# A change to a kernel

A Trainium2 kernel in Tile. Each change is traced through the code before it is run; then its result is given, and at the end why.

## The inputs

From the reference program:

~~~python
D_MODEL = 1024
BATCH = 1
SEQ = 512
DEPTH = 1
N_MEM = 256
D_MIX = D_MODEL
HEAD_DIM = 64
RET_WIDTH = D_MIX // 2
RWKV_WIDTH = D_MIX - RET_WIDTH
RET_HEADS = RET_WIDTH // HEAD_DIM
RWKV_HEADS = RWKV_WIDTH // HEAD_DIM
RET_CHUNK = 128
ROPE_BASE = 10000.0
DECAY_LORA = 64
AAA_LORA = 64
GATE_LORA = 160
RET_PROJ = 4 * RET_WIDTH
RWKV_PROJ = 3 * RWKV_WIDTH + DECAY_LORA + AAA_LORA + GATE_LORA
D_IN_PROJ = RET_PROJ + RWKV_PROJ
XATTN_HEADS = 4
XATTN_HEAD_DIM = D_MODEL // XATTN_HEADS
D_FF = 4 * D_MODEL
RMS_EPS = 1e-6
GN_EPS_RET = 1e-5
GN_EPS_RWKV = 64e-5
N_MIXERS = 4
N_HEADS_TOTAL = D_MODEL // HEAD_DIM
HPM = N_HEADS_TOTAL // N_MIXERS
GW = HPM * HEAD_DIM
MIX_WIDTH = GW * N_MIXERS
DIFF_QK_DIM = HEAD_DIM // 2
D_FF_2 = 2816
CONV_WIDTH = 3
NUM_BUCKETS = 32
MAX_EXACT = NUM_BUCKETS // 2
MAX_DISTANCE = 128
N_BIAS_HEADS = 2 * HPM
Q_BLOCK = 128
CMP_LEN = 32
CMP_STRIDE = 16
SEL_LEN = 64
N_SEL = 16
WINDOW = 512
FORCED_SCORE = 1.0e4
NEG = -1.0e30
EPS = 1e-6
def setup_inputs(seed=0):
    out = dict(first_inputs(seed))
    for name, value in second_inputs(seed + 1).items():
        if name != "x":
            out[name + "_2"] = value
    return out
def setup_inputs(seed=0):
    import zlib
    import numpy as np
    out = dict(_drawn_inputs(seed))
    spreads = {}
    factors = {'ret_gn_w': 2.909,
     'ret_gn_b': 6.914,
     'rwkv_w_up': 8.0,
     'rwkv_a0': 3.73,
     'rwkv_a_up': 3.728,
     'rwkv_k_k': 3.344,
     'rwkv_k_a': 2.977,
     'rwkv_gn_w': 3.242,
     'rwkv_gn_b': 8.0,
     'norm_xattn': 8.0,
     'norm_mem': 7.541,
     'norm_mix_g_2': 8.0,
     'norm_ffn_g_2': 8.0,
     'diff_qnorm_g_2': 8.0,
     'diff_knorm_g_2': 8.0,
     'diff_lambda_2': 24.256,
     'diff_subln_g_2': 41.865,
     'fox_qnorm_g_2': 8.0,
     'fox_knorm_g_2': 8.0,
     'fox_b_f_2': 36.571,
     'nsa_qnorm_g_2': 8.0,
     'nsa_knorm_g_2': 8.0,
     'ffn_conv_b_2': 23.691,
     'nsa_pe_2': 3.518}
    for name, (base, spread) in spreads.items():
        noise = np.random.default_rng([zlib.crc32(name.encode()), seed]).standard_normal(out[name].shape)
        drawn = base * np.exp(spread * noise) if base else spread * noise
        out[name] = __import__('jax').numpy.asarray(drawn.astype(out[name].dtype))
    for name, factor in factors.items():
        out[name] = (out[name] * factor).astype(out[name].dtype)
    return out
~~~

## The kernel

This version passes the check below. Parts that the changes do not touch are left out, as marked.

~~~python
import itertools
import math
from contextlib import ExitStack
import numpy as np
import concourse.bass as bass
import concourse.tile as tile
from concourse import mybir
F32 = mybir.dt.float32
F32R = mybir.dt.float32r
I32 = mybir.dt.int32
AF = mybir.ActivationFunctionType
OP = mybir.AluOpType
AX = mybir.AxisListType
PSUM = bass.MemoryType.PSUM
DRAM = bass.MemoryType.DRAM
S = 512
D = 1024
NT = 4
KT = 8
MEM = 256
FF = 4096
FF2 = 2816
EPS = 1e-6
LNEXP, SILU, SIGM = "natural_log_exp_and_others", "silu_and_others", "sigmoid_and_others"
SETS = {AF.Ln: (LNEXP,), AF.Exp: (LNEXP,), AF.Silu: (SILU,), AF.Sin: (SILU,), AF.Sigmoid: (SIGM,), AF.Tanh: (SIGM, SILU)}
NE = 10
PEND = 1
FI = (0, 1, 3, 4, 9, 12, 15, 17, 19, 22, 23, 24, 25, 27, 30, 32)
LA = 2
RAW2 = 1
MID = 2
ADB = 2
ADQ = "scalar"
# ... lines 34 to 40 stand in the diff
BP = (0, 1, 2, 3)
KAPPA = math.exp(-0.5)
OFFS = 32.0 * KAPPA
SH_PERM = np.concatenate([np.arange(64) + 64 * h for j in range(4) for h in (2 * j + 1, 2 * j)])
def _cols(v):
    v = np.asarray(v).reshape(-1)
    n = -(-v.size // 128)
    out = np.zeros(n * 128, v.dtype)
    out[:v.size] = v
    return out.reshape(n, 128).T
def _rows(a):
    a = np.asarray(a)
    out = np.zeros((128, a.shape[1]), a.dtype)
    out[:a.shape[0]] = a
    return out
def _bucket(dist):
    n = np.maximum(dist, 0)
    f = np.float32
    large = 16 + (np.log(np.maximum(n, 1).astype(f) / f(16)) / f(math.log(128 / 16)) * f(16)).astype(np.int32)
    return np.where(n < 16, n, np.minimum(large, 31))
def _tables(x):
    f = np.float32
    sh = SH_PERM
    half = np.arange(128) // 64
    s, t = np.arange(128)[:, None], np.arange(128)[None]
    tm = {"norm_mix": _cols(x["norm_mix"])}
    t0, tr, t1, t2, tb = {}, {}, {}, {}, {}
    t0["ident"] = np.eye(128, dtype=f)
    t0["ones"] = np.ones((128, 128), f)
    t0["omean"] = np.full((128, 128), 1.0 / D, f)
    t0["bones"] = (half[:, None] == half[None]).astype(f)
    t0["sel32"] = np.tile(np.eye(32, dtype=f), (4, 1))
    for n in ("norm_mem", "norm_xattn", "norm_mlp", "norm_final", "norm_mix_g_2", "norm_ffn_g_2", "ada_b_2", "c_2"):
        t0[n] = _cols(x[n])
    t0["bmean"] = (t0["bones"] / 64.0).astype(f)
    t1["bswap"] = (half[:, None] != half[None]).astype(f)
    t1["heads"] = np.concatenate([(s % 64 < t)[:, :64], (s % 64 <= t)[:, :64]], axis=1).astype(f)
    tr["causal"] = (s <= t).astype(f)
    t1["reset"] = np.broadcast_to((np.arange(520) % 65 > 0).astype(f), (128, 520))
    log_g = np.log(1.0 - 2.0 ** (-5.0 - np.arange(8, dtype=np.float64)))
    i = np.arange(128, dtype=np.float64)
    gq, gc = np.zeros((128, 4, 128)), np.zeros((128, 4))
    for h in range(8):
# ... lines 84 to 109 left out
    t2["bmean32"] = ((quarter[:, None] == quarter[None]) / 32.0).astype(f)
    d = s - np.arange(512)[None] + 384
    t2["neg"] = np.where(d < 0, f(-1e30), f(0))
    t2["negs"] = np.where(d <= 0, f(-1e30), f(0))
# ... lines 114 to 118 left out
    t2["nsel"] = _rows(nsel.reshape(4, 512))
    t2["cvalid"] = (np.arange(128)[:, None] >= 31).astype(f)
    rep = lambda v, n: np.tile(np.asarray(v).reshape(-1), n)[:, None]
    t2["dq"], t2["dk"] = rep(x["diff_qnorm_g_2"], 4), rep(x["diff_knorm_g_2"], 4)
    t2["sub"] = rep(x["diff_subln_g_2"], 2)
    t2["fq"], t2["fk"] = rep(x["fox_qnorm_g_2"], 2), rep(x["fox_knorm_g_2"], 2)
    t2["nq"] = rep(x["nsa_qnorm_g_2"], 2)
    nk = np.asarray(x["nsa_knorm_g_2"])[0]
    t2["nkc"] = rep(nk[0], 2)
    t2["nsw"] = np.concatenate([nk[1], nk[2]])[:, None]
    t2["bf"] = _cols(x["fox_b_f_2"])
    t2["lam"] = np.broadcast_to(np.asarray(x["diff_lambda_2"]).reshape(1, 128), (128, 128))
    tb["rel"] = _rows(np.asarray(x["rel_bias_2"]))
    t2["pe"] = np.asarray(x["nsa_pe_2"])[0].transpose(0, 2, 1).reshape(128, 32)
    cw = np.asarray(x["ffn_conv_w_2"])[0]
    for i in range(3):
        t2[f"cw{i}"] = _cols(cw[i])
    t2["cb"] = _cols(x["ffn_conv_b_2"])
    return t0, tr, t1, t2, tb, tm
# ... lines 138 to 144 left out
    def add(w, cols, rows=None):
# ... lines 146 to 214 left out
class _Program:
# ... lines 216 to 219 left out
        self.wp = pool("wp", bufs=2)
# ... lines 221 to 242 left out
        return self.tc.tile_pool(name="ps", bufs=1, space=PSUM, reuse_waits="tile")
    def bank(self, tag):
        return self.ps.tile([128, 512], F32, tag=tag, bufs=self.pbufs[tag], name=tag)
    def mmps(self):
        return self.bank("mm")
    def axps(self):
        return self.bank("ax")
    def act(self, out, in_, func=AF.Copy, **k):
        want = SETS.get(func)
        if want is None:
            return self.nc.scalar.activation(out=out, in_=in_, func=func, **k)
        if self.aset not in want:
            self.aset = want[0]
            load = self.nc.scalar.preload_act_table_set(self.aset).ins
            for x in self.aseg:
                self.after(load, x)
            self.aload, self.aseg = load, []
        i = self.nc.scalar.activation(out=out, in_=in_, func=func, **k)
        self.after(i.ins, self.aload)
        self.aseg.append(i.ins)
        return i
# ... lines 264 to 266 left out
    def tt(self, out, a, b, op, eng=None):
        return (eng or self.nc.vector).tensor_tensor(out, a, b, op=op)
# ... lines 269 to 274 left out
    def mm(self, out, lhsT, rhs, start, stop, **k):
        return self.nc.tensor.matmul(out, lhsT, rhs, start=start, stop=stop, **k)
# ... lines 277 to 279 left out
    def split(self, hi, lo, src):
        self.act(hi, src)
        self.tt(lo, src, hi.bitcast(F32), OP.subtract)
    def half(self, src, n, i):
        t = self.wp.tile([128, 1024], F32, tag="wraw", bufs=2, name="wraw")[:, :n]
# ... lines 285 to 292 left out
    def fetch(self, nk, ncol, between=None):
# ... lines 294 to 297 left out
        hi, lo = [self.wp.tile([128, 2048], F32R, tag=t, name=t)[:, :n] for t in ("whi", "wlo")]
        for i in range(2):
            r, s = self.half(src, n // 2, i)
            for z in range(2 if between else 1):
# ... lines 302 to 305 left out
                self.split(hi[:, d], lo[:, d], r[:, c])
# ... lines 307 to 369 left out
    def gemm_n(self, acts, evac, nt=NT, kmajor=False, tag="mm"):
        nk, ncol, hi, lo = self.chunk()
        ah, al = acts
        tok = lambda t: slice(128 * t, 128 * t + 128)
        if kmajor:
            ps = [self.axps()[:, :ncol] for _ in range(nt)]
            for k in range(nk):
                for t, o in enumerate(ps):
                    self.mm3(o, ah(k)[:, tok(t)], al(k)[:, tok(t)], hi[:, k], lo[:, k], k == 0, k == nk - 1)
# ... lines 379 to 383 left out
        for g in range(0, nt, 2):
            ps = self.bank(tag)
            for i in range(2):
                t = tok(g + i)
# ... lines 388 to 408 left out
    def first_norm(self, GA, p1, pr, xp):
        nc = self.nc
        x = p1.tile([128, 4128], F32, tag="lo16", name="xin")[:, :KT * S].rearrange("p (k s) -> p k s", s=S)
# ... lines 412 to 423 left out
        for k in range(KT):
# ... lines 425 to 436 left out
        def finish():
# ... lines 438 to 441 left out
            for k in range(KT):
                self.stt(x[:, k], x[:, k], g[:, k:k + 1], r, OP.mult, OP.mult)
            for k in range(KT):
                self.split(h[0][:, k], h[1][:, k], x[:, k])
# ... lines 446 to 493 left out
    def ret_half(self, u, acts, rt, tabs, rc=None, finish=None, drain=None):
        nc, c = self.nc, self.c
        cosd, sins = tabs
        qN = rt.tile([128, NT, 256], F32, tag="qN", name="qN")
        kN = rt.tile([128, NT, 256], F32, tag="kN", name="kN")
        vN = rt.tile([128, NT, 256], F32, tag="vN", name="vN")
        sg = rt.tile([128, 2, S], F32, tag="sg", name="sg")
        def rope(dst, scale):
            def evac(t0, n, ps):
                t = slice(t0, t0 + n)
                p4 = ps.rearrange("p i (h e) -> p i h e", e=64)
                t1 = rt.tile([128, 2, 4, 64], F32, tag="rope1", bufs=2, name="rope1")[:, :n]
                t2 = rt.tile([128, 2, 4, 2, 32], F32, tag="rope2", bufs=2, name="rope2")[:, :n]
                cs = cosd[:, t].rearrange("p i z e -> p i (z e)").unsqueeze(2).broadcast_to([128, n, 4, 64])
                self.tt(t1, p4, cs, OP.mult)
                for z in range(2):
                    sn = sins[:, t, z].unsqueeze(2).broadcast_to([128, n, 4, 32])
                    src = ps.rearrange("p i (h z e) -> p i h z e", z=2, e=32)[:, :, :, 1 - z]
                    self.tt(t2[:, :, :, z], src, sn, OP.mult)
                o = dst[:, t].rearrange("p i (h e) -> p i h e", e=64)
                t2f = t2.rearrange("p i h z e -> p i h (z e)")
# ... lines 515 to 520 left out
        def ev_v(t0, n, ps):
            if rc is None:
                self.act(vN[:, t0:t0 + n], ps)
                return
            for i in range(n):
                self.act(vN[:, t0 + i], ps[:, i], AF.Copy, scale=rc[:, t0 + i:t0 + i + 1])
# ... lines 527 to 545 left out
        for t in range(3):
            for j in range(2):
                for h in range(2):
                    f = slice(128 * j + 64 * h, 128 * j + 64 * h + 64)
                    self.mm(kv[64 * h:64 * h + 64, t, j], kN[:, t, f], vN[:, t, f], True, True)
        R = rt.tile([128, 3, 2, 64], F32, tag="R", name="R")
        gc = c["gc"][:, 2 * u:2 * u + 2].unsqueeze(2).broadcast_to([128, 2, 64])
        self.tt(R[:, 0], kv[:, 0], gc, OP.mult)
        for t in (1, 2):
            self.tt(R[:, t], R[:, t - 1], kv[:, t], OP.add)
            self.tt(R[:, t], R[:, t], gc, OP.mult)
        for j in range(2):
            jj = 2 * u + j
            f = slice(128 * j, 128 * j + 128)
            qT = rt.tile([128, S], F32, tag="qT", bufs=2, name="qT")
            kT = rt.tile([128, S], F32, tag="kT", bufs=2, name="kT")
# ... lines 562 to 570 left out
            sT = rt.tile([128, 2, NT, 128], F32, tag="sT", bufs=1, name="sT")
            for h in range(2):
                r = slice(64 * h, 64 * h + 64)
                sp = self.axps().rearrange("p (t i) -> p t i", t=NT)
                for t in range(NT):
                    tok = slice(128 * t, 128 * t + 128)
                    self.mm(sp[:, t], kT[r, tok], qT[r, tok], True, True)
# ... lines 578 to 580 left out
            for t in range(NT):
                tok = slice(128 * t, 128 * t + 128)
                for h in range(2):
                    r = slice(64 * h, 64 * h + 64)
                    self.mm(yp[r, tok], vN[:, t, 128 * j + 64 * h:128 * j + 64 * h + 64], sT[:, h, t], True, t == 0)
                    if t:
                        self.mm(yp[r, tok], R[r, t - 1, j], qT[r, tok], False, True)
            y = rt.tile([128, S], F32, tag="y", bufs=2, name="y")
            self.act(y, yp)
            z = self.group_norm(rt, y, 1e-5, self.hgw[:, jj:jj + 1], self.p["ret_gn_b"][:, jj:jj + 1])
# ... lines 591 to 594 left out
        p1 = self.p1
# ... lines 596 to 605 left out
    def t2(self, name):
        return self.rw.tile([128, S], F32, tag="t2", bufs=self.n2, name=name)
    def tv(self, name):
        return self.rw.tile([128, S], F32, tag="tv", bufs=4, name=name)
    def t4(self, name):
        return self.rw.tile([128, 2 * S], F32, tag="t4", bufs=self.n4, name=name)
# ... lines 612 to 616 left out
    def rwkv(self, acts, GA, p1, pers, rw):
        self.p1, self.rw, self.pers = p1, rw, pers
        self.n2, self.n4 = N2, N4
# ... lines 620 to 624 left out
        def early():
            o = p1.tile([128, 4128], F32, tag="lo16", name="xo")[:, :KT * S].rearrange("p (k s) -> p k s", s=S)
# ... lines 627 to 631 left out
            for k in range(4):
                self.split(y[0][:, k], y[1][:, k], raw[k // 2][:, k % 2 * S:(k % 2 + 1) * S])
# ... lines 634 to 639 left out
        for op in ORDER.split():
# ... lines 641 to 655 left out
        for k in range(4):
            self.split(y[0][:, 4 + k], y[1][:, 4 + k], yw[k])
        return y, o, [self.gemm_t(self.acts_of(y), None, base=4 * i, ks=[4, 5, 6, 7], kmajor=True, tag=t) for i, t in enumerate(HOLD)]
    def rwkv_lora(self, acts):
        nc, p, p1 = self.nc, self.p, self.p1
# ... lines 661 to 671 left out
        both = p1.tile([128, 4128], F32, tag="lo16", name="sgwa")
# ... lines 673 to 695 left out
    def rwkv_a(self, j, acts, lo, vs):
        nc, c, p, p1 = self.nc, self.c, self.p, self.p1
        sgw, aa = lo[0][:, j], lo[1][:, j]
        col = slice(j, j + 1)
        r, k = self.t2("r"), self.t2("k")
        self.gemm_t(acts, lambda m, ps: self.shift(r if m == 0 else k, ps, "mu_r" if m == 0 else "mu_k", j))
        if j % 2 == 0:
            for m in range(2):
                vs[j + m] = self.tv("v")
            self.gemm_t(acts, lambda m, ps: self.shift(vs[j + m], ps, "mu_v", j + m))
        v = vs[j]
        yield
        flat = sgw.rearrange("p c i -> p (c i)")
        nc.vector.tensor_tensor_scan(flat, c["reset"], flat, 0.0, OP.mult, OP.add)
        Pt = self.rw.tile([128, 8, 65], F32, tag="Pt", name="Pt")
        self.act(Pt, sgw, AF.Exp, scale=-KAPPA, bias=self.const(OFFS))
        Q = sgw[:, :, 1:]
        ch = lambda t: t.rearrange("p (c i) -> p c i", i=64)
        self.act(Q, Q, AF.Exp, scale=KAPPA, bias=self.const(-OFFS))
        pc = p1.tile([128, 8], F32, name=f"pc{j}")
        self.ts(pc, Pt[:, :, 64], math.exp(-OFFS))
        sq = self.t2("sq")
        self.act(sq, k, AF.Square, scale=p["k_k"][:, col])
        ss = self.axps()
        self.mm(ss, c["bones"], sq, True, True)
        rn = sq
        self.ts(rn, ss, 1e-24, None, OP.max)
        self.act(rn, rn, AF.Ln, scale=2.0 ** 30)
        self.act(rn, rn, AF.Exp, scale=-0.5, bias=self.const(15.0 * math.log(2.0)))
        kk = self.t2("kk")
        self.tt(kk, rn, rn, OP.mult)
        self.stt(kk, ss, 1e-24, kk, OP.max, OP.mult)
        self.stt(rn, kk, 3.0, rn, OP.subtract, OP.mult)
        self.stt(kk, k, self.hkk[:, col], rn, OP.mult, OP.mult)
        ar = self.t4("ar").rearrange("p (w s) -> p w s", w=2)
        at, rt = ar[:, 0], ar[:, 1]
        self.tt(ch(at), ch(kk), Pt[:, :, 0:64], OP.mult)
        kb = self.t4("kb")
        kh, bh = [bass.AP(kb.tensor, kb.offset + 64 * w, [list(kb.ap[0]), [256, NT], [192 - 128 * w, 2], [1, 64]])
                  for w in range(2)]
        cz = lambda t: t.rearrange("p (t z) i -> p t z i", z=2)
        self.stt(kk, kk, -1.0, aa, OP.mult, OP.mult)
        self.tt(bh, cz(ch(kk)), cz(Q), OP.mult)
        kp = self.t2("kp")
        self.ts(kp, aa, p["k_a"][:, col], self.omu["k_a"][:, col])
        self.tt(kp, k, kp, OP.mult)
        self.tt(ch(rt), ch(r), Pt[:, :, 1:65], OP.mult)
        yb = self.t4("yb").rearrange("p (b s) -> p b s", s=S)
        self.stt(yb[:, 1], r, p["r_k"][:, col], kp, OP.mult, OP.mult)
        self.tt(kh, cz(ch(kp)), cz(Q), OP.mult)
        yield
        bo = self.axps()
        self.mm(bo, c["bswap"], yb[:, 1], True, True)
        self.tt(yb[:, 1], v, bo, OP.mult)
        R = self.pers.tile([128, NT, 4, 64], F32, name=f"R{j}")
        bN = self.pers.tile([128, NT, 128], F32, name=f"bN{j}")
        to = self.pers.tile([128, 8, 32], F32, name=f"to{j}")
        kN = self.t2("kN").rearrange("p (t f) -> p t f", t=NT)
        vN = self.t2("vN").rearrange("p (t f) -> p t f", t=NT)
        swap = lambda z: slice(64 - 64 * z, 128 - 64 * z)
        same = lambda z: slice(64 * z, 64 * z + 64)
        def trans(src, dst):
            ps = self.axps().rearrange("p (t f) -> p t f", t=NT)
            for t in range(NT):
                self.tr(ps[:, t], src(t))
            dst(ps)
        tok = lambda x: (lambda t: x[:, 128 * t:128 * t + 128])
        hm = self.rw.tile([128, 16, 2, 64], F32, tag="hm", name="hm")
        self.heads_mm(kb, ar, hm)
        tb, qk = [hm[:, :, w].rearrange("p (u z) i -> p u z i", z=2) for w in range(2)]
        for z in range(2):
            for b in range(2):
                q = slice(64 - 64 * z + 32 * b, 96 - 64 * z + 32 * b)
                nc.sync.dma_start(self.tsc[j, :, 2 * z + b].rearrange("u s t -> s u t"),
                                  tb[q, :, z, 32 * b:32 * b + 32])
            self.act(to[64 * z:64 * z + 32], tb[64 - 64 * z:96 - 64 * z, :, z, 32:64])
        trans(tok(v), lambda ps: self.act(vN, ps))
        gv = self.axps().rearrange("p (t f) -> p t f", t=NT)
        for t in range(NT):
            for h in range(2):
                for z in range(2):
                    self.mm(gv[same(z), t, 64 * h:64 * h + 64], tb[same(z), 4 * h + t, z],
                            vN[same(z), t, 64 - 64 * h:128 - 64 * h], True, True)
        self.act(R[:, :, 1:3].rearrange("p t z e -> p t (z e)"), gv)
        trans(tok(at), lambda ps: self.act(
            R.rearrange("p t z e -> p t (z e)")[:, :, 0:256].rearrange("p t (z e) -> p t z e", e=64)[:, :, 0:4:3],
            ps.rearrange("p t (z e) -> p t z e", e=64)))
        for z in range(2):
            def place(ps, z=z):
                self.act(bN[same(z)], ps[swap(z)])
                self.act(kN[same(z)], ps[same(z)])
            trans(lambda t, z=z: kb[:, 256 * t + 128 * z:256 * t + 128 * z + 128], place)
        h2 = self.pers.tile([128, 2, NT, 64], F32, name=f"h2{j}")
        for z in range(2):
            ps = self.axps()[:, :256].rearrange("p (t e) -> p t e", t=NT)
            w = slice(64 * z, 64 * z + 64)
            for t in range(NT):
                for h in range(2):
                    self.mm(ps[64 * h:64 * h + 64, t], kN[w, t, 64 * h:64 * h + 64],
                            vN[w, t, 64 - 64 * h:128 - 64 * h], True, True)
            self.act(h2[:, z], ps)
        yq = [self.axps()[:, :256].rearrange("p (t i) -> p t i", t=NT) for z in range(2)]
        for t in range(NT):
            for h in range(2):
                for z in range(2):
                    self.mm(yq[z][swap(h), t], vN[same(z), t, 64 - 64 * h:128 - 64 * h], qk[same(z), 4 * h + t, z], True, True)
        for z in range(2):
            self.act(cz(ch(yb[:, 0]))[:, :, z], yq[z])
        nc.sync.dma_start(self.rts[j], rt)
        for z in range(2):
            nc.sync.dma_start(self.qbs[j, same(z)], qk[swap(z), :, z])
        nc.sync.dma_start(self.ybs[j], yb)
        yield dict(R=R, bN=bN, h2=h2, pc=pc, to=to)
    def rwkv_b(self, j):
        nc = self.nc
        U = self.rw.tile([128, 2 * S], F32, tag="U", bufs=NU, name="U").rearrange("p (s t) -> p s t", s=32)
        N = self.rw.tile([128, 8, 32], F32, tag="subN", name="subN")
        src = self.tsc[j].rearrange("u b s t -> (u b) (s t)")
        for q in range(4):
            r = slice(32 * q, 32 * q + 32)
            nc.gpsimd.dma_start(U[r].rearrange("p s t -> p (s t)"), src)
        nc.gpsimd.memset(N, 0.0)
        for q in range(4):
            r = slice(32 * q, 32 * q + 32)
            nc.gpsimd.memset(N[r].rearrange("p c t -> p (c t)")[:, q:256:36], 1.0)
        for s in range(31):
            n, w = s // 4 + 1, 31 - s
            v = self.rw.tile([128, 256], F32, tag="subt", bufs=2, name="subt")[:, :n * w]
            v = v.rearrange("p (c t) -> p c t", t=w)
            eng = nc.gpsimd if j in BP else nc.vector
            self.tt(v, N[:, 0:n, s:s + 1].broadcast_to([128, n, w]),
                    U[:, s:s + 1, s + 1:32].broadcast_to([128, n, w]), OP.mult, eng)
            o = N[:, 0:n, s + 1:32]
            self.tt(o, o, v, OP.add, eng)
        dst = self.nsc[j].rearrange("u b (c q) t -> q (u b) c t", q=4)
        for q in range(4):
            nc.gpsimd.dma_start(dst[q], N[32 * q:32 * q + 32])
    def rwkv_c(self, j, st, gl, yw):
# ... lines 834 to 843 stand in the diff
        Wf = W.rearrange("p t z e -> p t (z e)")
        def blocks(M, src, dst, fin):
            for g in range(2):
                ps = self.axps().rearrange("p (t f) -> p t f", t=2)
                for t in range(2):
                    for h in range(2):
                        for z in range(2):
                            q = slice(64 * z + src, 64 * z + src + 32)
                            self.mm(ps[64 * z + dst:64 * z + dst + 32, t, 128 * h:128 * h + 128],
                                    M[q, 4 * h + 2 * g + t], Wf[q, 2 * g + t, 128 * h:128 * h + 128], True, True)
                for z in range(2):
                    q = slice(64 * z + dst, 64 * z + dst + 32)
                    fin(z, Wf[q, 2 * g:2 * g + 2], ps[q])
        def copy(z, o, ps):
            if z:
                nc.vector.tensor_copy(o, ps)
            else:
                self.act(o, ps)
        blocks(D, 0, 0, copy)
        yield 1
        blocks(to, 0, 32, lambda z, o, ps: self.tt(o, o, ps, OP.add))
        yield 1
        blocks(D, 32, 32, copy)
        yield 1
        FT = self.t2("FT").rearrange("p (z t e) -> p z t e", z=2, t=NT)
        Hs = self.t2("Hs").rearrange("p (z t e) -> p z t e", z=2, t=NT)
        pcv = pc.rearrange("p (t z) -> p z t", z=2)
        id2 = c["id2"].unsqueeze(1).broadcast_to([128, NT, 64])
        for z in range(2):
            w = slice(64 * z, 64 * z + 64)
            pf = self.axps()[:, :256].rearrange("p (t e) -> p t e", t=NT)
            for t in range(NT):
                for h in range(2):
                    self.mm(pf[64 * h:64 * h + 64, t], W[w, t, 3 * h], bN[w, t, 64 * h:64 * h + 64], True, True)
            self.tt(FT[:, z], pf, id2, OP.add)
            ph = self.axps()[:, :256].rearrange("p (t e) -> p t e", t=NT)
            for t in range(NT):
                for h in range(2):
                    self.mm(ph[64 * h:64 * h + 64, t], bN[w, t, 64 * h:64 * h + 64], W[w, t, 1 + h], True, True)
# ... lines 883 to 900 stand in the diff
        for n in range(1, 8):
            t, z = divmod(n - 1, 2)
            if n == 1:
                nc.vector.tensor_copy(Sx[:, 1], Hs[:, 0, 0])
            else:
                ps = self.axps()
                for h in range(2):
                    r = slice(64 * h, 64 * h + 64)
                    self.mm(ps[r, :64], FT[r, z, t], Sx[r, n - 1], True, True)
                self.stt(Sx[:, n], ps[:, :64], pc[:, n - 1:n], Hs[:, z, t], OP.mult, OP.add)
            for h in range(2):
                r = slice(64 * h, 64 * h + 64)
                self.mm(yi[64 - 64 * h:128 - 64 * h, 64 * n:64 * n + 64], Sx[r, n], rt[r, 64 * n:64 * n + 64], True, True)
            yield 1
        y = yb[:, 0]
        self.tt(y[:, 64:], y[:, 64:], yi[:, 64:], OP.add)
        z = self.group_norm(None, y, 64e-5, self.hgw[:, j:j + 1], p["rwkv_gn_b"][:, j:j + 1], self.t2)
        self.tt(z, z, yb[:, 1], OP.add)
        pg = self.axps()
        f = slice(128 * j, 128 * j + 128)
        self.mm(pg, p["gup0"][:, f], gl[0], True, False)
        self.mm(pg, p["gup1"][:, f], gl[1], False, True)
        yw[j] = self.tv("yw")
        self.tt(yw[j], z, pg, OP.mult)
    def mem_kv(self, GA):
        nc = self.nc
        x = self.rw.tile([128, KT, MEM], F32, name="mx")
        nc.scalar.dma_start(x, self.a["memT"].rearrange("p (k s) -> p k s", s=MEM))
        yield
        acc, sq, y, r = [t[:, z * MEM:(z + 1) * MEM] for t in (self.t2("macc"), self.t2("mr")) for z in range(2)]
        for k in range(KT):
            self.act(sq if k else acc, x[:, k], AF.Square)
            if k:
                self.tt(acc, acc, sq, OP.add)
        ss = self.mmps()[:, :MEM]
        self.mm(ss, self.c["omean"], acc, True, True)
        get = dict(rs_y=y, r=r)
        self.nrsqrt(None, ss, EPS, "r", n=MEM, alloc=get.__getitem__)
        g = self.halved(self.p1, self.p["norm_mem"], "gmem")
        for k in range(KT):
            self.stt(x[:, k], x[:, k], g[:, k:k + 1], r, OP.mult, OP.mult)
        yield
        t = GA.tile([128, 2, KT, MEM], F32R, tag="GAh", name="memh")
        f = GA.tile([128, 2, KT, MEM], F32, tag="GAl", name="memf")
        hh, hl, fh, fl = t[:, 0], t[:, 1], f[:, 0], f[:, 1]
        for k in range(KT):
            self.split(hh[:, k], hl[:, k], x[:, k])
        acts = ((lambda k: hh[:, k]), (lambda k: hl[:, k]))
        yield
        def ev_k(m, ps):
            t = fl[:, m]
            self.act(t, ps)
            nc.sync.dma_start(self.kvs[:, m * MEM:(m + 1) * MEM], t)
        for i in range(4):
            self.gemm_t(acts, ev_k, n=MEM, base=2 * i)
            yield
        vv = self.kvs[:, KT * MEM:].rearrange("p (t e) -> p t e", t=2)
        for i in range(4):
            def ev_v(g, n, ps):
                t = fh[:, 2 * i:2 * i + 2]
                self.act(t, ps)
                nc.sync.dma_start(vv[:, :, 256 * i:256 * i + 256], t)
            self.gemm_n(acts, ev_v, nt=2)
            yield
    def acts_of(self, t):
        h, l = t
        return (lambda k: h[:, k]), (lambda k: l[:, k])
    def pair(self, pool, tag):
        return tuple(pool.tile([128, KT, S], F32R, tag=tag + z, name=tag + z) for z in "hl")
    def sumsq(self, pool, acc, k, src, scale=None, tag="sq", eng=None):
        kw = {} if scale is None else dict(scale=scale)
        if k == 0:
            self.act(acc, src, AF.Square, **kw)
        else:
            sq = pool.tile([128, S], F32, tag=tag, bufs=2, name=tag)
            self.act(sq, src, AF.Square, **kw)
            self.tt(acc, acc, sq, OP.add, eng or self.nc.gpsimd)
    def split_scaled(self, hi, lo, src, scale):
        self.act(hi, src, AF.Copy, scale=scale)
        self.stt(lo, src, scale, hi.bitcast(F32), OP.mult, OP.subtract)
    def out_proj(self, GB, xp, y, o, X, drain):
        h = self.pair(GB, "GB")
        acc = xp.tile([128, S], F32, tag="acc", bufs=2, name="acc")
        def ev(m, ps):
            x = X[:, m]
            self.tt(x, o[:, m], ps, OP.add)
            self.sumsq(xp, acc, m, x)
            self.split_scaled(h[0][:, m], h[1][:, m], x, self.p["norm_xattn"][:, m:m + 1])
        for d in drain:
            d(ev)
        return h, acc
    def xattn(self, GA, GB, GC, xp, qp, X, h, acc):
        nc, c = self.nc, self.c
        kv = tuple(GC.tile([128, 4096], F32R, tag="GC" + z, name="GC" + z) for z in "hl")
        def reload(i):
            for z, raw in enumerate(self.halves(self.kvs[:, 2048 * i:2048 * i + 2048])):
                g = slice(2048 * i + 1024 * z, 2048 * i + 1024 * z + 1024)
                self.split(kv[0][:, g], kv[1][:, g], raw)
        kk = [t[:, :2048].rearrange("p (k s) -> p k s", s=MEM) for t in kv]
# ... lines 1000 to 1012 left out
        def project():
            q = [qp.tile([128, 2, S], F32R, tag="q" + z, bufs=2, name="q" + z) for z in "hl"]
# ... lines 1015 to 1019 left out
        def scores(hd, q):
            P = qp.tile([128, NT, MEM], F32, tag="xP", bufs=XPB, name="xP")
            for g in range(2):
                sp = self.axps().rearrange("p (t s) -> p t s", t=2)
                for t in range(2):
                    tok = slice(128 * (2 * g + t), 128 * (2 * g + t) + 128)
                    for e in range(2):
                        self.mm3(sp[:, t], q[0][:, e, tok], q[1][:, e, tok], kk[0][:, 2 * hd + e], kk[1][:, 2 * hd + e],
                                 e == 0, e == 1)
                mx = xp.tile([128, 2], F32, tag="xmx", bufs=2, name="xmx")
                nc.vector.tensor_reduce(mx, sp, axis=AX.X, op=OP.max)
                self.tt(mx, mx, nsc[:, 2 * g:2 * g + 2], OP.mult)
                sm = xp.tile([128, 2], F32, tag="xsm", bufs=2, name="xsm")
                p = P[:, 2 * g:2 * g + 2]
                for t in range(2):
                    self.act(p[:, t], sp[:, t], AF.Exp, scale=sc[:, 2 * g + t:2 * g + t + 1], bias=mx[:, t:t + 1],
# ... lines 1036 to 1040 left out
        def values(hd, P):
            PT = [qp.tile([128, 2, S], F32R, tag="PT" + z, bufs=1, name="PT" + z) for z in "hl"]
# ... lines 1043 to 1060 left out
        P = scores(0, q[0])
        for hd in range(1, 4):
            if hd < 3:
                q[hd + 1] = project()
            R = P
            P = scores(hd, q[hd])
            values(hd - 1, R)
# ... lines 1068 to 1078 left out
    def mlp(self, GA, GB, GC, xp, mp, X, h, acc, p2):
# ... lines 1080 to 1085 left out
        A = p2.tile([128, KT], F32, name="n2A")
        raw = None
        for g in range(4):
# ... lines 1089 to 1094 left out
            def ev(m, ps):
# ... lines 1096 to 1098 left out
                self.split(u[0][:, m], u[1][:, m], t)
# ... lines 1100 to 1115 left out
    def ada_step(self, ap, g, k):
# ... lines 1117 to 1128 left out
        if k == KT - 1:
# ... lines 1130 to 1140 left out
    def ada_setup(self):
        self.csil = self.cst.tile([128, KT], F32, name="csil")
# ... lines 1143 to 1149 left out
    def shift_pair(self, pool, i):
        v = pool.tile([128, KT, 2], F32R, name=f"sh{i}")
# ... lines 1152 to 1164 left out
    def adaptive(self, h, X, A, r, sh, tmp):
        for k in range(KT):
# ... lines 1167 to 1174 left out
        ps = self.axps()
# ... lines 1176 to 1206 left out
    def soft_rows(self, pool, maps, fac, own=False):
        nc = self.nc
        nm = len(maps)
        mx = pool.tile([128, 8], F32, tag="mx", bufs=3, name="mx")
        sm = pool.tile([128, 8], F32, tag="sm", bufs=3, name="sm")
        E = []
        for z, (q, k, i, n, bias) in enumerate(maps):
# ... lines 1214 to 1224 left out
            nc.vector.tensor_tensor_reduce(out=e, in0=ps, in1=bias, scale=1.0, scalar=-3.0e38,
                                           op0=OP.add, op1=OP.max, accum_out=mx[:, z:z + 1])
            E.append(e)
        self.ts(mx[:, :nm], mx[:, :nm], -1.0)
        for z in range(nm):
            self.act(E[z], E[z], AF.Exp, bias=mx[:, z:z + 1], accum_out=sm[:, z:z + 1])
# ... lines 1231 to 1273 left out
    def block2_attn(self, drain, comb, x2, reload, qa):
# ... lines 1275 to 1307 left out
        def rows(hh, z=None):
            return slice(64 * hh, 64 * hh + 64) if z is None else slice(64 * hh + 32 * z, 64 * hh + 32 * z + 32)
# ... lines 1310 to 1341 left out
        def rest_chunk():
            dv.append(ap.tile([128, NT, 256], F32, tag="v", bufs=2, name="v"))
            halves = [self.chunk() for _ in range(2)]
            for t in range(NT):
                ps = self.mmps()[:, :400]
                for k in range(KT):
                    _, _, hi, lo = halves[k // 4]
                    tok = slice(128 * t, 128 * t + 128)
                    self.mm3(ps, acts[0](k)[:, tok], acts[1](k)[:, tok], hi[:, k % 4], lo[:, k % 4], k == 0, k == KT - 1)
# ... lines 1351 to 1397 left out
        def n_units():
            vs, vw = heads_of(rest, 0)(0), heads_of(rest, 64)(0)
            for m in range(2):
                st = {}
                for i in range(NT):
                    def s1(m=m, i=i, st=st):
                        maps = []
                        for b in range(3):
                            for hh in range(2):
                                bt = nb[2 * m + hh]
                                q = nq[m][rows(hh)]
                                if b == 0:
                                    n = 7 + 8 * i
                                    maps.append((q, kc2[rows(hh)], i, n, self.bias_view(bt, 415 - 128 * i, n, 16)))
                                else:
                                    n = 128 * (i + 1)
                                    maps.append((q, (ks2 if b == 1 else kw2)[rows(hh)], i, n,
# ... lines 1415 to 1437 left out
        def d_units():
            db["t"] = bias_set(0)
            for m in range(2):
                st = {}
                for i in range(NT):
                    def s1(m=m, i=i, st=st):
                        maps = []
                        for hh in range(2):
                            for z in range(2):
                                r = rows(hh, z)
                                maps.append((dq[m][r], dk[m][r], i, 128 * (i + 1),
                                             self.bias_view(db["t"][2 * m + hh], 384 - 128 * i, 128 * (i + 1))))
                        fac = [lambda sm: self.ts(sm[:, 1:4:2], sm[:, 1:4:2], nlam)]
                        E, sm = self.soft_rows(ap, maps, fac)
                        for hh in range(2):
                            self.ts(E[2 * hh], E[2 * hh], sm[:, 2 * hh:2 * hh + 1])
                            self.stt(E[2 * hh], E[2 * hh + 1], sm[:, 2 * hh + 1:2 * hh + 2], E[2 * hh], OP.mult, OP.add)
# ... lines 1455 to 1485 left out
        def f_units():
            for m in range(2):
                st = {}
                for i in range(NT):
                    def s1(m=m, i=i, st=st):
                        maps = []
                        n = 128 * (i + 1)
                        for hh in range(2):
                            hd = 2 * m + hh
                            if i == 0:
                                pn = self.axps()
                                self.mm(pn, c["nsel"][0:4, 128 * hd:128 * hd + 128], cum, True, True)
                                st["n", hh] = ap.tile([128, S], F32, tag="bt", bufs=4, name="nck")
                                self.act(st["n", hh], pn)
                            bt = ap.tile([128, 512], F32, tag="E", bufs=self.nE, name="fbt")
                            self.stt(bt[:, :n], st["n", hh][:, :n], cq[:, i, hd:hd + 1],
                                     c["neg"][:, 384 - 128 * i:512], OP.add, OP.add)
                            maps.append((fq[m][rows(hh)], fk[m][rows(hh)], i, n, bt[:, :n]))
# ... lines 1504 to 1517 left out
        def s_units():
            for m in range(2):
                st = {}
                for i in range(NT):
                    def s1(m=m, i=i, st=st):
                        n = 128 * (i + 1)
                        E = []
                        for hh in range(2):
                            ps = self.axps()[:, :n]
                            self.mm(ps, sq_[m][rows(hh), 128 * i:128 * i + 128], sk[m][rows(hh), :n], True, True)
# ... lines 1528 to 1550 left out
        o = op.tile([128, KT, S], F32, tag="o", name="o")
# ... lines 1552 to 1574 left out
    def ffn2(self, GA, GC, fp, X, drain, r, h, out):
# ... lines 1576 to 1582 left out
        f = 0
        for g, nk in enumerate((8, 8, 6)):
            u = self.pair(GA, "GA") if g % 2 == 0 else self.pair(GC, "GC")
            for i in range(nk):
                st = {}
                def ev(m, ps, b=None):
                    if m == 0:
                        x = gs[f % 2]
                        if b is None:
                            self.act(x[:, 2:], ps)
                        else:
                            self.tt(x[:, 2:], ps, r, OP.mult)
                            self.act(x[:, 2:], x[:, 2:], AF.Identity, bias=b)
                        t = fp.tile([128, S], F32, tag="ft", bufs=2, name="ft")
                        self.ts(t, x[:, 0:S], p["cw0"][:, f:f + 1], p["cb"][:, f:f + 1])
                        self.stt(t, x[:, 1:S + 1], p["cw1"][:, f:f + 1], t, OP.mult, OP.add)
                        self.stt(t, x[:, 2:S + 2], p["cw2"][:, f:f + 1], t, OP.mult, OP.add)
                        self.act(t, t, AF.Silu)
                        st["t"] = t
                    else:
                        t = st["t"]
                        if b is None:
                            self.tt(t, t, ps, OP.mult)
                        else:
                            v = fp.tile([128, S], F32, tag="ft", bufs=2, name="fv")
                            self.tt(v, ps, r, OP.mult)
                            self.stt(t, v, b, t, OP.add, OP.mult)
                        self.split(u[0][:, i], u[1][:, i], t)
                if f < RAW2:
                    drain[f](ev)
                else:
                    self.gemm_t(acts, ev, kmajor=f == RAW2)
                f += 1
            gt = self.mods(5)
            def ev2(m, ps):
                x = X[:, m]
                self.stt(x, ps, gt[:, m:m + 1], x, OP.mult, OP.add)
                if g == 2:
                    nc.sync.dma_start(out[:, m * S:(m + 1) * S], x)
            for i in range(4):
                self.gemm_t(self.acts_of(u), ev2, base=2 * i)
    def run(self, plan, out):
        nc, tc = self.nc, self.tc
        self.plan = list(plan)
        d = lambda n, s: self.dr.tile(s, F32, name=n)
        self.tsc, self.nsc = d("tsc", [4, 8, 4, 32, 32]), d("nsc", [4, 8, 4, 32, 32])
        self.rts, self.qbs, self.ybs = d("rts", [4, 128, S]), d("qbs", [4, 128, 8, 64]), d("ybs", [4, 128, 2, S])
        self.kvs, self.xs, self.yrs = d("kvs", [128, 4096]), d("xs", [128, 4096]), d("yrs", [128, 2048])
        self.bsc = d("bsc", [8, 640])
        right = lambda n: tc.tile_pool(name=n, bufs=1, side="right", reuse_waits="tile")
        left = lambda n: tc.tile_pool(name=n, bufs=1, reuse_waits="tile")
        x3 = lambda ap: ap.rearrange("p (k s) -> p k s", s=S)
        pps = ExitStack()
        self.ps = pps.enter_context(self.psum(mm=3, ax=5))
        ga, xs = ExitStack(), ExitStack()
        GA = ga.enter_context(left("GA"))
        with right("p1") as p1:
            with right("pr") as pr:
                with right("xin") as xp, right("ret") as rt:
                    acts, tabs, scaled, rc, finish, drain = self.first_norm(GA, p1, pr, xp)
                    self.hgw = pr.tile([128, 4], F32, name="hgwr")
                    self.ts(self.hgw, self.p["ret_gn_w"], -0.5)
                    acts = self.ret_half(0, acts, rt, scaled, rc, finish, drain)
                    self.load_tables(p1, 2)
                    self.ret_half(1, acts, rt, tabs)
            self.hgw = p1.tile([128, 4], F32, name="hgw")
            self.ts(self.hgw, self.p["rwkv_gn_w"], -0.5)
            with right("pers") as pers, right("rw") as rw:
                y, o, drain = self.rwkv(acts, GA, p1, pers, rw)
                self.ada_setup()
            X = xs.enter_context(left("X")).tile([128, KT, S], F32, name="X")
            GB = xs.enter_context(left("GB"))
            xp = xs.enter_context(left("xp"))
            h, acc = self.out_proj(GB, xp, y, o, X, drain)
        gb = ExitStack()
        p2 = gb.enter_context(right("p2"))
        with right("bv") as bp:
            self.bias_tables(bp)
        with right("GC") as GC:
            with right("qp") as qp:
                h, acc = self.xattn(GA, GB, GC, xp, qp, X, h, acc)
            self.load_tables(p2, 3)
            with right("mp") as mp:
                s1, s2, A, raw = self.mlp(GA, GB, GC, xp, mp, X, h, acc, p2)
        xp2 = gb.enter_context(right("X2"))
        X2 = xp2.tile([128, KT, S], F32, tag="x", name="phi")
        nc.scalar.dma_start(X2.rearrange("p k s -> p (k s)")[:, :2048], self.a["phi"])
        op = gb.enter_context(right("O"))
        tmp = op.tile([128, KT, S], F32, tag="o", name="h2t")
        pps.close()
        pps = ExitStack()
        self.ps = pps.enter_context(self.psum(mm=2, ax=3, pt=2, po=1))
# ... lines 1675 to 1684 left out
        def reload():
            xl.append(xp2.tile([128, KT, S], F32, tag="x", name="X2"))
# ... lines 1687 to 1695 left out
        with left("at") as ap:
            o = []
            def split_o():
                self.flush()
                og.append(self.pair(GA, "GA"))
                for z, k in enumerate(order[:6]):
                    self.split(og[0][0][:, z], og[0][1][:, z], o[0][:, k])
# ... lines 1703 to 1707 left out
            def residual():
                X = xl[0]
                for k in range(KT):
# ... lines 1711 to 1716 left out
        for z, k in enumerate(order[6:]):
            self.split(og[0][:, 6 + z], og[1][:, 6 + z], o[:, k])
        with left("GB2") as GB, left("GC2") as GC, right("fp") as fp, self.psum(mm=5, ax=3) as self.ps:
            raw = self.pair(GC, "GC")
            A = fp.tile([128, KT], F32, name="n3A")
# ... lines 1722 to 1733 left out
            def stats():
# ... lines 1735 to 1737 left out
                tmp = op.tile([128, KT, S], F32, tag="o", name="h3t")
# ... lines 1739 to 1748 left out
def kernel(**inputs):
# ... lines 1750 to 1760 left out
    for n in ("x", "mem"):
        a = x[n][0].T
        arrays[n + "T"] = np.ascontiguousarray(a.reshape(KT, 128, -1).transpose(1, 0, 2)).reshape(128, -1)
    ada = x["ada_w_2"][0].reshape(KT, 128, 3, 2048)
# ... lines 1765 to 1771 left out
    out = nc.dram_tensor("out_0_dram", (128, KT * S), F32, kind="ExternalOutput").ap()
# ... lines 1773 to 1775 left out
    y = np.asarray(r.results[0]["out_0_dram"]).reshape(128, KT, S)
    return np.ascontiguousarray(y.transpose(2, 1, 0)).reshape(1, S, D)
~~~

## The check

Each version is built for the chip and then run in the instruction-level simulator with its race detector on. The run must end, and the outputs must be finite and agree with the reference within bounds. A version can fail by a data race, a semaphore race, a deadlock, NaN or inf, wrong values, a read of memory that it has not written, or a refusal by the build. The simulator fills memory that was never written with NaN and refuses most reads of bytes that still belong to an earlier tile. Tile gives a tile its slot at its first write; tiles of one tag take their slots in the order in which the code first writes them, while other ready work may be reordered; a deadlock over slots is found when the kernel is built. The race detector takes semaphore waits and drains, with what follows from them, as order. Queue order serves between TensorE's matmuls and transposes, except in the row-tile case below; on another engine it does not order a compute instruction's write after an earlier compute instruction's read, whatever the distance. It also counts as data races, when nothing orders them, two engines on one PSUM bank and 32-partition quadrant, reads included; two matmuls from different row tiles of one tiling mode into one bank and quadrant; and two Pool instructions in which different Q7 cores both read or both write the same 16 partitions, the cores being counted from each operand's start partition. A wait on an engine's compute instruction covers its earlier compute instructions. Most reads of SBUF or PSUM bytes last written under another tensor's name are refused, padding included.

## Change 1, to the kernel above

~~~diff
--- before.py
+++ after.py
@@ -34,7 +34,7 @@
 HOLD = (("mm", "mm", "mm", "ax"), ("ax", "ax"))
 MID2 = 2
 N2 = 6
-N4 = 3
+N4 = 2
 NU = 1
 XPB = 2
 ORDER = "m1 a0 m1 a0 a0 b0 a1 a1 a1 b1 a2 a2 a3 a2 b2 a3 a3 b3 c0 c1 c2 c3 m9 Y"
@@ -834,10 +834,15 @@
         nc, c, p = self.nc, self.c, self.p
         W, bN, h2, pc, to = st["R"], st["bN"], st["h2"], st["pc"], st["to"]
         rt = self.t2("crt")
-        Qb = self.t2("Qb").rearrange("p (u i) -> p u i", i=64)
+        if j == 0:
+            self.Qb = self.rw.tile([128, 8, 2, 64], F32, tag="Qb", name="Qb")
+            nc.gpsimd.memset(self.Qb, 0.0)
+        Qb = self.Qb
         yb = self.t4("cyb").rearrange("p (b s) -> p b s", s=S)
         nc.sync.dma_start(rt, self.rts[j])
-        nc.sync.dma_start(Qb, self.qbs[j])
+        for z in range(2):
+            w = slice(64 * z, 64 * z + 64)
+            nc.sync.dma_start(Qb[w, :, z], self.qbs[j, w])
         nc.sync.dma_start(yb, self.ybs[j])
         D = self.rw.tile([128, 8, 32], F32, tag="D", bufs=2, name="D")
         nc.gpsimd.dma_start(D, self.nsc[j].rearrange("u b s t -> (b s) u t"))
@@ -883,18 +888,14 @@
             self.tt(Hs[:, z], h2[:, z], ph, OP.add)
             self.tt(Hs[:, z], Hs[:, z], pcv[:, z].unsqueeze(2).broadcast_to([128, NT, 64]), OP.mult)
         yield 1
-        cz = lambda t: t.rearrange("p (t z i) -> p t z i", z=2, i=64)
-        pe = [self.axps().rearrange("p (h t i) -> p h t i", h=2, t=NT) for z in range(2)]
         for h in range(2):
+            pe = self.axps()
             for t in range(NT):
-                for z in range(2):
-                    w = slice(64 * z, 64 * z + 64)
-                    self.mm(pe[z][:, h, t], Wf[w, t, 128 * h:128 * h + 128], Qb[w, 4 * h + t], True, True)
-        for z in range(2):
-            for h in range(2):
-                for o, r in ((rt, slice(64 * h, 64 * h + 64)), (yb[:, 0], slice(64 - 64 * h, 128 - 64 * h))):
-                    o = cz(o)[r, :, z]
-                    self.tt(o, o, pe[z][r, h], OP.add)
+                self.mm(pe[:, 128 * t:128 * t + 128], Wf[:, t, 128 * h:128 * h + 128],
+                        Qb[:, 4 * h + t].rearrange("p z i -> p (z i)"), True, True)
+            k, v = slice(64 * h, 64 * h + 64), slice(64 - 64 * h, 128 - 64 * h)
+            self.tt(rt[k], rt[k], pe[k], OP.add)
+            self.tt(yb[v, 0], yb[v, 0], pe[v], OP.add)
         yield 1
         Sx = self.t2("Sx").rearrange("p (n e) -> p n e", n=8)
         yi = self.axps()
~~~

### Trace

1. The diff, in order.
 - `N4 = 3` becomes `N4 = 2`: the count of slots of tag `t4` in pool `rw`, each `[128, 2 * S]` F32, 4096 bytes per partition.
 - `rwkv_c` head: `Qb` leaves tag `t2` and becomes `self.Qb`, `[128, 8, 2, 64]`, tag `Qb`, created and cleared by Pool at `j == 0`. Two DMAs per `j` fill `Qb[w, :, z]` from `self.qbs[j, w]`.
 - `rwkv_c` middle: two `pe` banks split by z become one `pe` bank per h. Sixteen matmuls of K=64, N=64 become eight of K=128, N=128. Eight adds become four, on contiguous views.

2. Space. Dropping one `t4` slot frees 4096 bytes per partition. `Qb` adds 8*2*64*4 = 4096 bytes. The pool total for these two items is unchanged, so space does not grow.

3. New `Qb`: who writes its bytes first? `nc.gpsimd.memset(self.Qb, 0.0)` covers all 1024 elements per partition. For z=0 the DMA fills partitions 0 to 63, column block z=0, and for z=1 partitions 64 to 127, block z=1. The off blocks stay 0 for every j. The source `self.qbs[j, same(z)]` was written from `qk[swap(z), :, z]` as `[64, 8, 64]`, and `Qb[w, :, z]` is `[64, 8, 64]`. Memset before DMA, and the matmul reads of j before the DMA writes of j+1, are dependencies on one named tile, which Tile tracks through its access history. The DMAs step partitions only in dim 0. This closes.

4. The matmul values. For h=0, t=2: lhsT `Wf[:, 2, 0:128]` is `[128, 128]`, and rhs is `Qb[:, 2]` as `[128, 128]`. Column 64z+i is nonzero only on rows of half z, so output column 128*2 + 64z + i is the old `pe[z][:, h, t]` sum at i. The old code placed it at `cz(o)[r, :, z]`, which is token 128t + 64z + i, the same place. For h=1, t=3 the rhs is `Qb[:, 7]` and the output is columns 384 to 511. Rows `k` go to `rt` and rows `v` = 64-64h to `yb[:, 0]`, as before. The zero blocks multiply entries of `W`, which are written on both halves by `R[:, :, 1:3]` and the `at` transpose. One output bank is 512 fp32, exactly 2 KiB. No partial sum stays open across the four column groups, because each matmul has start and stop true, so the clearing of written bits costs nothing here. This closes.

5. The adds take `rt` or `yb` from SBUF and `pe` from PSUM, one PSUM input each, which VectorE allows by the Trainium skill's PSUM page. Output and input start on the same partitions. The last matmul of a `pe` writes all four quadrants, and the first read is a tracked dependency on the tile. No Pool instruction touches PSUM. Legal.

6. The slot count, traced through `rwkv_a`. Tiles of tag `t4`: `ar = self.t4("ar")`, `kb = self.t4("kb")`, `yb = self.t4("yb")`. First writes for j=0 in code order:
 - `self.tt(ch(at), ch(kk), Pt[:, :, 0:64], OP.mult)` writes `ar`: slot 0.
 - `self.tt(bh, cz(ch(kk)), cz(Q), OP.mult)` writes `kb`: slot 1.
 - `self.stt(yb[:, 1], r, ..., kp, ...)` is the first write of `yb`. With three slots it took slot 2. With two it must wait for a release of `ar` or of `kb`.

7. Can `ar` be released before `yb` is written? Its later accessors are `self.tt(ch(rt), ch(r), ...)`, `self.heads_mm(kb, ar, hm)`, `trans(tok(at), ...)` and `nc.sync.dma_start(self.rts[j], rt)`. None reads `yb` directly, so reordering might seem to rescue it. The test is whether one of them hangs on `yb` by another route. `trans` draws its output from `self.axps()`, tag `ax`, 5 banks. Before it, in code order, stands `bo = self.axps()`, whose first write is `self.mm(bo, c["bswap"], yb[:, 1], True, True)`. Tiles of one tag are first written in code order, so the `ax` tile of `trans(tok(at))` cannot be written until `bo` has been. `bo` reads `yb[:, 1]`, which waits for the slot. The cycle is: `yb` waits for `ar` release, that for the `at` transpose, that for `bo`, that for `yb`.

8. Can `kb` be released instead? Its last readers are `trans(lambda t, z=z: kb[:, 256 * t + 128 * z:...], place)` for z=0 and 1, again through `self.axps()` after `bo`. The same cycle follows. The body of `heads_mm` is left out, but it is not needed, since both `trans` calls are printed.

9. Does the generator order break this? `a0` runs to the second yield with `ar`, `kb` and `yb` all touched, and the transposes come in the next `a0` step, after `bo`. Interleaved `m1` and `b0` steps use `t2`, `U` and `subN`, which free no `t4` slot. `self.n2, self.n4 = N2, N4` sets the count directly, and `t4` passes `bufs=self.n4`. Lines 620 to 624 are left out; nothing printed changes `n4` afterwards. The same demand of three live tiles returns for j=1, 2 and 3.

10. `rwkv_c` alone needs only `cyb`, one `t4` tile per call, so two slots suffice there. The count was apparently sized for that phase. It is the first phase, `a0`, that fails.

11. Weighing. The block-diagonal rewrite is consistent in shapes, values and ordering. The slot reduction makes a cycle between tag `t4` and tag `ax` in the first trip of `rwkv_a`, on every schedule and before any value matters. The forecast is a slot deadlock found when the kernel is built.

Verdict before the run: it deadlocks (chance of passing: 3 in 100).

### Result

The version deadlocked.

~~~text
DeadlockException: Deadlock detected!
Tile xo_4375 (needed by I-4376, InstDMACopy from kernel.py::628) is waiting for a slot of tag 'lo16' of pool 'p1' (bufs=1); all of that tag's slots are held by sgwa_1536.
Tile subN_2228 (needed by I-2233, InstMemset from kernel.py::817) is waiting for a slot of tag 'subN' (without tag= or offset=, a tile's tag is its name) of pool 'rw' (bufs=1); all of that tag's slots are held by subN_1896.
Tile memh_3857 (needed by I-3859, InstActivation from kernel.py::253) is waiting for a slot of tag 'GAh' of pool 'GA' (bufs=1); all of that tag's slots are held by GAh_593.
Tile Pt_2468 (needed by I-2469, InstActivation from kernel.py::260) is waiting for a slot of tag 'Pt' (without tag= or offset=, a tile's tag is its name) of pool 'rw' (bufs=1); all of that tag's slots are held by Pt_2070.
Tile yb_1764 (needed by I-1765, InstTensorScalarPtr from kernel.py::274) is waiting for a slot of tag 't4' of pool 'rw' (bufs=2); all of that tag's slots are held by ar_1755, kb_1757.
Tile mm_2374 (needed by I-2375, InstMatmult from kernel.py::276) is waiting for a slot of tag 'mm' (without tag= or offset=, a tile's tag is its name) of pool 'ps' (bufs=3); all of that tag's slots are held by mm_2015, mm_2042, mm_2347.
Tile whi_2403 (needed by I-2407, InstActivation from kernel.py::253) is waiting for a slot of tag 'whi' (without tag= or offset=, a tile's tag is its name) of pool 'wp' (bufs=2); all of that tag's slots are held by whi_2005, whi_2337.
Tile wraw_2501 (needed by I-2502, InstDMACopy from kernel.py::305) is waiting for a slot of tag 'wraw' (without tag= or offset=, a tile's tag is its name) of pool 'wp' (bufs=2); all of that tag's slots are held by wraw_2405, wraw_2409.
If the tiles on a line above must be live at the same time, raise bufs= for their tag or give some of them another tag.
  line 1774, in kernel: with tile.TileContext(nc) as tc, ExitStack() as ctx:
~~~

## Trying a fix

Steps 6 to 8 found it: `yb_1764` waits for tag `t4` with bufs=2, held by `ar_1755` and `kb_1757`. `N4 = 2` set it off. A third slot is needed in phase a; lending it to `Qb` in phase c keeps the space unchanged.

~~~diff
--- before.py
+++ after.py
@@ -35,5 +35,5 @@
 MID2 = 2
 N2 = 6
-N4 = 2
+N4 = 3
 NU = 1
 XPB = 2
@@ -836,5 +836,5 @@
         rt = self.t2("crt")
         if j == 0:
-            self.Qb = self.rw.tile([128, 8, 2, 64], F32, tag="Qb", name="Qb")
+            self.Qb = self.t4("Qb").rearrange("p (u z i) -> p u z i", u=8, z=2)
             nc.gpsimd.memset(self.Qb, 0.0)
         Qb = self.Qb
~~~

Three `t4` slots let `ar`, `kb` and `yb` live together, as before the change. `ORDER` puts every `a` step before `c0`, so `Qb` can then hold one slot and leave two for `cyb`. The 4096 bytes of the separate tag go, so three `t4` slots cost what the original did. The risk is a left-out user of `t4` during phase c, or a fault in the block-diagonal product that the deadlock hid; both look small. Chance of passing: 88 in 100.

The patched version passed the check.

The run confirms that the build now ends and that the block-diagonal product passes; the patched version was not run on a chip. The patch cures the fault. It gives up `N4 = 2` and, from `c0` to `c3`, one slot that `cyb` could otherwise rotate through. Keeping tag `Qb` beside three `t4` slots is another place, at 4096 more bytes per partition; whether they fit was not run.

## Why change 1 failed

The rule is that a tile gets its slot at its first write, and that first writes within one tag keep code order; it comes from the statement of the check. Two tags can therefore close a cycle that neither has alone. The passing kernel was protected by `N4 = 3`. A release of `ar` alone would be enough for `yb`, but moving the `at` transpose ahead of `bo` need not bring it about: `self.heads_mm(kb, ar, hm)` also reads `ar` and stands after `bo`, and the tag that its output takes is in left-out lines.

On a chip. The build stops while the instructions are being ordered, so no program exists and nothing reaches a chip.

The trace in hindsight. The forecast was right, and steps 6 to 8 decided it. The body of `heads_mm` is left out; the cycle does not need it, since the printed `trans` calls suffice. Step 9 notes that lines 620 to 624, after `self.n2, self.n4 = N2, N4`, are left out; the bufs=2 in the message settles that doubt. Step 10's remark on how the count was sized is a guess. The rewrite that steps 3 to 5 closed could not execute in the failing version. The patched version keeps it, with `Qb` in a `t4` slot, and passes, so its values and its order stand under the check.

To carry over. When a slot count of a shared tag is lowered, list every tile of that tag in each user, not only in the code being rewritten, and, where all slots are held, check whether an older tile can be released before the next one's first write, following order through other tags such as the PSUM banks.
